# A change to a kernel

A Trainium2 kernel in Tile for eight cores. Each change is traced through the code before it is run; then its result is given, and at the end why.

## The inputs

From the reference program:

~~~python
D_MODEL = 1024
BATCH = 1
SEQ = 512
DEPTH = 2
CHUNK = 64
Q_BLOCK = 128
HEAD_DIM = 64
D_MIX = D_MODEL
A_HEADS = 6
A_LEFT_CHUNKS = 8
A_REL_MAX = 128
A_NUM_REL = CHUNK + A_REL_MAX
B_HEADS = 5
IDX_HEADS = 8
IDX_DIM = 32
TOPK_MAX = 256
C_HEADS = 5
C_Q_RANK = 384
C_KV_RANK = 256
C_NOPE = 64
C_ROPE = 32
C_V = 64
D_FF = 2816
ROPE_THETA = 10000.0
EPS = 1e-6
NEG = -1e30
A_W = A_HEADS * HEAD_DIM
B_W = B_HEADS * HEAD_DIM
C_W = C_HEADS * C_V
IN_SIZES = (A_W, A_W, A_W, B_W, B_W, B_W, IDX_HEADS * IDX_DIM, IDX_DIM, IDX_HEADS,
            C_Q_RANK, C_KV_RANK, C_ROPE)
D_IN = 3 * A_W + 3 * B_W + IDX_HEADS * IDX_DIM + IDX_DIM + IDX_HEADS + C_Q_RANK + C_KV_RANK + C_ROPE
kernel_name = "hybrid_streaming_chunkattn_dsa_mla_macaron"
_drawn_inputs = setup_float32
def setup_float32(seed: int = 0) -> dict:
    key = jax.random.key(0)
    ks = jax.random.split(key, 20)
    f32 = jnp.float32
    def nrm(k, shape, scale):
        return jax.random.normal(k, shape, f32) * scale
    def gain(k, n):
        return 1.0 + 0.02 * jax.random.normal(k, (DEPTH, n), f32)
    return {
        "x": jax.random.normal(ks[0], (BATCH, SEQ, D_MODEL), f32),
        "ffn1_norm": gain(ks[1], D_MODEL),
        "ffn1_w_gate": nrm(ks[2], (DEPTH, D_MODEL, D_FF), D_MODEL ** -0.5),
        "ffn1_w_up": nrm(ks[3], (DEPTH, D_MODEL, D_FF), D_MODEL ** -0.5),
        "ffn1_w_down": nrm(ks[4], (DEPTH, D_FF, D_MODEL), D_FF ** -0.5),
        "mix_norm": gain(ks[5], D_MODEL),
        "w_in": nrm(ks[6], (DEPTH, D_MODEL, D_IN), D_MODEL ** -0.5),
        "a_rel_bias": nrm(ks[7], (DEPTH, A_HEADS, A_NUM_REL), 0.1),
        "c_q_norm": gain(ks[8], C_Q_RANK),
        "c_kv_norm": gain(ks[9], C_KV_RANK),
        "c_w_uq": nrm(ks[10], (DEPTH, C_Q_RANK, C_HEADS * (C_NOPE + C_ROPE)), C_Q_RANK ** -0.5),
        "c_w_ukv": nrm(ks[11], (DEPTH, C_KV_RANK, C_HEADS * (C_NOPE + C_V)), C_KV_RANK ** -0.5),
        "w_out": nrm(ks[12], (DEPTH, D_MIX, D_MODEL), D_MIX ** -0.5),
        "ffn2_norm": gain(ks[13], D_MODEL),
        "ffn2_w_gate": nrm(ks[14], (DEPTH, D_MODEL, D_FF), D_MODEL ** -0.5),
        "ffn2_w_up": nrm(ks[15], (DEPTH, D_MODEL, D_FF), D_MODEL ** -0.5),
        "ffn2_w_down": nrm(ks[16], (DEPTH, D_FF, D_MODEL), D_FF ** -0.5),
        "final_norm": 1.0 + 0.02 * jax.random.normal(ks[17], (D_MODEL,), f32),
    }
def setup_float32(seed=0):
    import zlib
    import numpy as np
    out = dict(_drawn_inputs(seed))
    spreads = {}
    factors = {'ffn1_norm': 3.369,
     'mix_norm': 3.299,
     'a_rel_bias': 5.274,
     'c_q_norm': 8.0,
     'c_kv_norm': 8.0,
     'ffn2_norm': 4.291,
     'final_norm': 2.871}
    for name, (base, spread) in spreads.items():
        noise = np.random.default_rng([zlib.crc32(name.encode()), seed]).standard_normal(out[name].shape)
        drawn = base * np.exp(spread * noise) if base else spread * noise
        out[name] = __import__('jax').numpy.asarray(drawn.astype(out[name].dtype))
    for name, factor in factors.items():
        out[name] = (out[name] * factor).astype(out[name].dtype)
    return out
def setup_inputs():
    return {k: jnp.asarray(v).astype(jnp.bfloat16) for k, v in setup_float32(0).items()}
~~~

## The kernel

This version passes the check below. Parts that the changes do not touch are left out, as marked.

~~~python
import numpy as np
import ml_dtypes
import concourse.bass as bass
from concourse import mybir
F16 = mybir.dt.float16
F32 = mybir.dt.float32
BF = mybir.dt.bfloat16
ACT = mybir.ActivationFunctionType
ALU = mybir.AluOpType
AX = mybir.AxisListType
PSUM = bass.MemoryType.PSUM
G8 = [list(range(8))]
ALL = ("core_a", "core_b", "hbm")
EPS = 1e-6
NSTEP = 19
# ... lines 16 to 24 left out
def _tables():
# ... lines 26 to 59 left out
    t["cb"] = np.concatenate([np.eye(128, dtype=np.float32), jj, two, np.ones((128, 128), np.float32), msel], 1).astype(bf)
    t["p2"] = np.ascontiguousarray(np.broadcast_to(2.0 ** -np.arange(1, NSTEP + 2), (64, NSTEP + 1))).astype(np.float32)
# ... lines 62 to 71 left out
def kernel(tc, ins, outs):
    nc = tc.nc
    V, S, P, GP = nc.vector, nc.scalar, nc.tensor, nc.gpsimd
    tabs = {k: nc.inline_tensor(v, name="tab_" + k) for k, v in _tables().items()}
    from contextlib import ExitStack
    with ExitStack() as es:
        cpool = es.enter_context(tc.tile_pool(name="const", bufs=1))
        wpool = es.enter_context(tc.tile_pool(name="ffw", bufs=2))
        apool = es.enter_context(tc.tile_pool(name="atw", bufs=1))
        spool = es.enter_context(tc.tile_pool(name="sb", bufs=1))
        tpool = es.enter_context(tc.tile_pool(name="tmp", bufs=1))
        t2pool = es.enter_context(tc.tile_pool(name="tmp2", bufs=2))
        t3pool = es.enter_context(tc.tile_pool(name="tmp3", bufs=3))
        fpool = es.enter_context(tc.tile_pool(name="tmpf", bufs=5))
        ps = es.enter_context(tc.tile_pool(name="ps", bufs=6, space=PSUM))
        pm = es.enter_context(tc.tile_pool(name="pm", bufs=2, space=PSUM))
        def acc():
            return ps.tile([128, 512], F32, name="acc")
# ... lines 90 to 103 stand in the diff
        for nm in ("ffn1_norm", "mix_norm", "ffn2_norm", "c_q_norm", "c_kv_norm", "final_norm"):
            src = ins[nm]
            if nm == "final_norm":
                v = src[:].rearrange("(t p) -> t p", p=128)
            else:
                v = src[:, :].rearrange("l (t p) -> (l t) p", p=128)
            n = v.shape[0]
            S.dma_start(out=gst[row:row + n, :], in_=v)
            goff[nm] = (row, n // 2 if nm != "final_norm" else n)
            row += n
        cf = cpool.tile([128, 448], F32, name="cf")
        GP.dma_start(out=cf[:], in_=tabs["cf"][:, :])
        r64, r32, ii2, onef = cf[:, 0:128], cf[:, 128:256], cf[:, 256:320], cf[:, 320:448]
        idh = cpool.tile([128, 128], F16, name="idh")
# ... lines 118 to 122 left out
        def later(out, in_):
            pend.append((out, in_))
        def pump(n, after=None):
            for i in range(min(n, len(pend))):
                out, in_ = pend.pop(0)
                d = nc.sync.dma_start(out=out, in_=in_)
                if after is not None:
                    tc.add_manual_dep(d.ins, after.ins.name, DEP, reason="prefetch window")
                if len(issued) >= OUTST:
                    tc.add_manual_dep(d.ins, issued[-OUTST].ins.name, DEP, reason="few prefetches in flight")
                issued.append(d)
# ... lines 134 to 156 left out
        def plan_wo(l):
# ... lines 158 to 160 left out
            attw[l].append(wo)
        def repl_att(l):
            w, wt, uq, ukv = attw[l]
            wrep = apool.tile([128, 8, 2, 4, 32], BF, name="wrep")
            uqn = apool.tile([128, 3, 5, 64], BF, name="uqn")
            ukn = apool.tile([128, 2, 5, 64], BF, name="ukn")
            uqr = apool.tile([128, 3, 5, 4, 32], BF, name="uqr")
            for i, c in ((0, 2368), (1, 3048)):
                GP.tensor_copy(wrep[:, :, i, :, :], wt[:, :, c:c + 32].unsqueeze(2).to_broadcast([128, 8, 4, 32]))
            GP.tensor_copy(ukn[:], ukv[:].rearrange("p k (h c) -> p k h c", c=128)[:, :, :, 0:64])
            uqv = uq[:].rearrange("p k (h c) -> p k h c", c=96)
            GP.tensor_copy(uqn[:], uqv[:, :, :, 0:64])
            for k in range(3):
# ... lines 174 to 183 stand in the diff
        maskt = cpool.tile([128, 512], BF, name="maskt")
        nc.sync.dma_start(out=maskt[:], in_=tabs["mask"][bass.ds(pid, 1)].rearrange("o p a -> (o p) a"))
        toep = cpool.tile([96, 2, 576], BF, name="toep")
        nc.sync.dma_start(out=toep[:], in_=tabs["toep"][bass.ds(pid, 1)].rearrange("o p a b -> (o p) a b"))
        brow = cpool.tile([12, 192], BF, name="brow")
# ... lines 189 to 194 stand in the diff
        V.tensor_copy(gains[:], gps[:])
        def gain(nm, l):
            r0, n = goff[nm]
            return gains[:, r0 + l * n: r0 + (l + 1) * n]
        HI0 = spool.tile([128, 8, 512], BF, name="b0")
        LO0 = spool.tile([128, 8, 512], BF, name="b1")
        g0 = gain("ffn1_norm", 0)
        for k in range(8):
            tp = ps.tile([128, 512], BF, name="acc")
            for a in range(4):
                P.transpose(tp[:, a * 128:(a + 1) * 128], X4[:, a, k * 128:(k + 1) * 128], idb)
            S.activation(HI0[:, k, :], tp[:], ACT.Copy, scale=g0[:, k:k + 1])
            V.scalar_tensor_tensor(LO0[:, k, :], tp[:], g0[:, k:k + 1], HI0[:, k, :], op0=ALU.mult, op1=ALU.subtract)
        xT = spool.tile([128, 8, 64], F32, name="xT")
        def load_residual():
            xps = pm.tile([128, 8, 64], BF, name="sm")
            for k in range(8):
                P.transpose(xps[:, k, :], xtok[:, k * 128:(k + 1) * 128], idb[0:64, 0:64])
            V.tensor_copy(xT[:], xps[:])
            S.activation(sq[:], xT[:], ACT.Square)
        mhalf = cpool.tile([64, 2], F32, name="mhalf")
        GP.memset(mhalf[:], -0.5)
        mone = cpool.tile([128, 1], F32, name="mone")
        GP.memset(mone[:], -1.0)
        rv = cpool.tile([64, 1], F32, name="rv")
        GP.memset(rv[:], 1.0)
        GR = cpool.tile([128, 8, 64], F32, name="GR")
        sq = cpool.tile([128, 8, 64], F32, name="sq")
        QD = cpool.tile([128, 2, 8, 128], F16, name="QD")
        GP.memset(QD[:], 0.0)
        QI = cpool.tile([128, 2, 8, 64], F16, name="QI")
        GP.memset(QI[:], 0.0)
        XB = cpool.tile([128, 6, 64], F32, name="XB")
        GP.memset(XB[:], 0.0)
        bT = cpool.tile([96, 2, 12], BF, name="bT")
        edr = nc.dram_tensor("edr", [12, 576], BF)
        biases = {}
        def build_bias():
            bps = pm.tile([96, 2, 12], BF, name="sm")
            for i in range(2):
                P.transpose(bps[:, i, :], brow[:, i * 96:(i + 1) * 96], idb[0:12, 0:12])
            V.tensor_copy(bT[:], bps[:])
            ev = fpool.tile([12, 576], BF, name="f2k")
            for c0, c1 in ((0, 288), (288, 576)):
                p_ = sm()
# ... lines 240 to 243 left out
        def load_bias(l):
            bt = cpool.tile([128, 3, 512], BF, name="bias")
            base = edr[:, :]
            for t in range(3):
                for g in range(2):
                    hrow = l * 6 + 2 * t + g
                    src = bass.AP(base.tensor, hrow * 576, [[1, 64], [1, 512]])
# ... lines 251 to 253 left out
        PC = ((0, 5), (5, 8))
# ... lines 255 to 259 left out
        def exchange(*jobs):
            with tc.collective(replica_groups=G8, shared_outs=[j[0] for j in jobs], sems=len(jobs)) as cc:
                for (o, i, kw), sem in zip(jobs, cc.sems):
                    inc = cc.remote_dma_broadcast_einops(o, i, remote_sem=sem, **kw)
                    cc.wait_inc(sem, inc, acquire=[o])
        def warm(n, after=None):
            p_ = sm()
            if after is not None:
                P.matmul(p_[0:1, 0:1], lhsT=after, rhs=after, start=True, stop=True)
            for _ in range(n):
                P.matmul(p_[:], lhsT=idb, rhs=cb[:, 0:512], start=True, stop=True)
        AG = dict(repeat="R p c -> S p R c")
# ... lines 272 to 281 left out
                xg = fpool.tile([128, b_ - a, 64], F32, name="f2k")
# ... lines 283 to 286 left out
        def rs_a():
            p_ = sm()
            for k in range(8):
                P.matmul(p_[0:64, 0:1], lhsT=sq[:, k, :], rhs=onef[:, 0:1], start=(k == 0), stop=(k == 7))
            vv = tpool.tile([64, 2], F32, name="nv")
            V.tensor_scalar(vv[:, 0:1], p_[0:64, 0:1], 1.0 / 1024, EPS, op0=ALU.mult, op1=ALU.add)
            V.tensor_scalar(vv[:, 1:2], vv[:, 0:1], rv[:], None, op0=ALU.mult)
            pw_ = tpool.tile([64, 2], F32, name="nrs")
            GP.tensor_tensor(pw_[:], vv[:], mhalf[:], op=ALU.pow)
            V.reciprocal(rv[:], vv[:, 0:1])
            return pw_
        def rs_b(pw_, nxt):
            dr = tpool.tile([64, 2, 64], F32, name="ndr")
            for i in range(2):
                V.tensor_scalar(dr[:, i, :], ii2[0:64, :], pw_[:, i:i + 1], None, op0=ALU.mult)
            p2_ = sm()
            P.matmul(p2_[:, 0:128], lhsT=onef[0:64, :], rhs=dr[:], start=True, stop=True)
            rc = tpool.tile([128, 2, 64], F32, name="rc")
            V.tensor_copy(rc[:], p2_[:, 0:128].rearrange("p (a b) -> p a b", b=64))
            GP.tensor_tensor(GR[:], gain(*nxt).unsqueeze(2).to_broadcast([128, 8, 64]),
                             rc[:, 0, :].unsqueeze(1).to_broadcast([128, 8, 64]), op=ALU.mult)
            return rc
        def ffn(l, which, precise, nxt, nxt_precise, npre=0, mid=None):
            wg, wu, wd = ffw[l, which]
            MS = (128, 128, 96)
            if precise:
                rhs = [[HI0[:, k, :] for k in range(8)], [LO0[:, k, :] for k in range(8)]]
            else:
                ht = spool.tile([128, 4096], F16, name="b0")
                hi = state["hi"]
                warm(6)
                exchange(*[(flat3(piece(ht, pc)), hi[:, pc[0]:pc[1], :].rearrange("p a b -> p (a b)"), AG) for pc in PC])
                rhs = [[piece(ht, pc)[:, :, k - pc[0], :] for pc in PC for k in range(*pc)]]
            np_ = len(rhs)
            G, U, acts = [], [], []
            CBs = []
            def silu(f):
                M = MS[f]
                CB = CBs[0]
                gs = fpool.tile([128, 512], F32, name="f2k")
                V.tensor_tensor(gs[0:M, :], G[f][0:M, :], CB[0:M], op=ALU.mult)
                th = fpool.tile([128, 512], F32, name="f2k")
                S.activation(th[0:M, :], gs[0:M, :], ACT.Tanh, scale=0.5)
                us = fpool.tile([128, 512], F32, name="f2k")
                V.tensor_tensor(us[0:M, :], U[f][0:M, :], CB[0:M], op=ALU.mult)
                V.scalar_tensor_tensor(gs[0:M, :], th[0:M, :], 1.0, gs[0:M, :], op0=ALU.add, op1=ALU.mult)
                hi = spool.tile([128, 512], F16, name=f"ah{f}")
                if precise:
                    V.tensor_tensor(us[0:M, :], gs[0:M, :], us[0:M, :], op=ALU.mult)
                    S.copy(hi[0:M, :], us[0:M, :])
                    lo = spool.tile([128, 512], F16, name=f"al{f}")
                    V.tensor_tensor(lo[0:M, :], us[0:M, :], hi[0:M, :], op=ALU.subtract)
                    acts.append((hi, lo))
                else:
                    V.tensor_tensor(hi[0:M, :], gs[0:M, :], us[0:M, :], op=ALU.mult)
                    acts.append((hi,))
            def gates(f, ks, i):
                for w, o in ((wg, G[f]), (wu, U[f])):
                    for k in ks:
# ... lines 346 to 351 stand in the diff
                if precise:
# ... lines 353 to 376 stand in the diff
            def down(dt, fs):
                if dt not in ys:
                    ys[dt] = acc()
                y = ys[dt]
                for f in fs:
                    for j, a in enumerate(acts[f]):
                        P.matmul(y[:], lhsT=wd[0:MS[f], f, dt * 128:(dt + 1) * 128], rhs=a[0:MS[f], :],
                                 start=(f == 0 and j == 0), stop=(f == 2 and j == np_ - 1))
# ... lines 385 to 391 stand in the diff
                else:
                    V.tensor_copy(dst, yv)
                if precise:
                    V.tensor_tensor(piece(yp[1], pc)[:, :, dt - pc[0], :], yv, dst, op=ALU.subtract)
            for dt in range(4):
                down(dt, (0, 1))
            for dt in range(4):
                down(dt, (2,))
# ... lines 400 to 409 stand in the diff
                for i in range(np_):
                    v_ = flat3(piece(yr[i], pc))
                    for r in range(8):
                        P.matmul(y[:, 0:w_], lhsT=idh[:], rhs=v_[:, r, :], start=(n == 0), stop=(n == 8 * np_ - 1))
                        n += 1
                xv = xT[:, pc[0]:pc[1], :].rearrange("p a b -> p (a b)")
                V.scalar_tensor_tensor(xv, y[:, 0:w_], 0.25, xv, op0=ALU.mult, op1=ALU.add)
                norm_piece(pc)
        def attn(l, precise, nxt):
            w, wrep, uqn, uqr, ukn, ukv = attw[l]
            hs = [state["hi"]] + ([state["lo"]] if precise else [])
            nh = len(hs)
            bias = biases[l]
            def proj(out, col):
                n = 0
                for p_ in hs:
                    for k in range(8):
                        P.matmul(out, lhsT=col(w[k]) if not isinstance(col, int) else wrep[:, k, col].rearrange("p a b -> p (a b)"), rhs=p_[:, k, :], start=(n == 0), stop=(n == 8 * nh - 1))
                        n += 1
            def cols(a, n=128):
                return lambda t: t[:, a:a + n]
            def b64(v, n):
# ... lines 432 to 452 stand in the diff
                for p_ in hs:
                    for k in range(8):
                        P.matmul(pw[64 * g:64 * g + 64, 0:8], lhsT=p_[:, k, :], rhs=w[k][:, 2400:2408],
                                 start=(n == 0), stop=(n == 8 * nh - 1))
                        n += 1
            kts = spool.tile([128, 8, 64], F16, name="ah0")
            pA = acc()
            for i in (3, 4, 5):
                proj(pA[:, i * 64:(i + 1) * 64], cols(i * 128))
            cv = pw_[:, 1:2]
            cb_ = rc[:, 1, :]
            xi = fpool.tile([128, 4, 64], F32, name="f2k")
            V.tensor_tensor(xi[:], r64v(pI, 4), b64(cb_, 4), op=ALU.mult)
            t1, t2 = rot(xi[:], 4, r32, 2)
            cb8 = tpool.tile([128, 64], F32, name="cb8")
            GP.tensor_scalar(cb8[:], cb_, 0.125, None, op0=ALU.mult)
            iw = tpool.tile([128, 4], F32, name="iw")
            V.tensor_copy(iw[0:64, :], pw[0:64, 0:8:2])
            V.tensor_copy(iw[64:128, :], pw[64:128, 1:8:2])
            ri = fpool.tile([128, 4, 64], F32, name="f2k")
            V.tensor_tensor(ri[:], t1[:, 0:4, :], t2[:, 0:4, :], op=ALU.add)
            NI = 2 if precise else 1
            rh = spool.tile([128, 2, 4, 64], F16, name="al0")
            ksrc = spool.tile([128, 3, 64], F16, name="ksrc")
            S.copy(rh[:, 0], ri[:])
            S.copy(ksrc[:, 0:3:2, :], ri[:, 2:4, :])
            if precise:
                V.tensor_tensor(rh[:, 1], ri[:], rh[:, 0], op=ALU.subtract)
# ... lines 481 to 484 left out
            KX = spool.tile([128, 3072], F16, name="b2")
            KI = KX[:, 0:1536].rearrange("p (r a b) -> p r a b", r=8, a=3)
            KR = KI[:, :, 2, :]
            KL = KX[:, 1536:3072].rearrange("p (r b) -> p r b", r=8)
            exchange((KX[:, 0:1536].rearrange("p (r b) -> p r b", r=8), ksrc[:].rearrange("p a b -> p (a b)"), AG))
            for j in range(4):
                sl = slice(32 * j, 32 * j + 32)
# ... lines 492 to 502 left out
            for g in range(2):
                sl = slice(64 * g, 64 * g + 64)
# ... lines 505 to 511 left out
            KT = spool.tile([128, 4096], F16, name="b1")
            KTa = KT[:, 0:1536].rearrange("p (r b) -> p r b", r=8)
            KTb = KT[:, 1536:4096].rearrange("p (r b) -> p r b", r=8)
            KTav = KTa.rearrange("p r (t k) -> p r t k", k=64)
            KTbv = KTb.rearrange("p r (t k) -> p r t k", k=64)
            VT = spool.tile([128, 4, 1024], F16, name="b0")
            TV = dict(repeat="R (a b) c -> S (R a) b c", sizes=dict(a=16, b=4))
# ... lines 519 to 526 left out
                rlu = fpool.tile([128, 2, 512], F16, name="f2k")
# ... lines 528 to 539 left out
            rl.append(dots(3))
            wsum(2, rl[2])
            wsum(3, rl[3])
            def bisect():
                sS = spool.tile([64, 512], F32, name="CB")
                rmx = tpool.tile([64, 1], F32, name="rmx")
                lo_ = tpool.tile([64, NSTEP + 1], F32, name="lo_")
                b_ = tpool.tile([64, NSTEP + 1], F32, name="b_")
                g_ = tpool.tile([64, NSTEP + 1], F32, name="g_")
                V.tensor_reduce(rmx[:], pS[0:64, :], axis=AX.X, op=ALU.max)
                V.tensor_reduce(lo_[:, 0:1], pS[0:64, :], axis=AX.X, op=ALU.min)
                V.tensor_tensor(sS[:], pS[0:64, :], maskt[0:64, :], op=ALU.add)
                rng = tpool.tile([64, 1], F32, name="rng")
                V.tensor_tensor(rng[:], rmx[:], lo_[:, 0:1], op=ALU.subtract)
                st = tpool.tile([64, NSTEP + 1], F32, name="steps")
                V.tensor_scalar(st[:], p2[:], rng[:], None, op0=ALU.mult)
                mB = spool.tile([64, 512], BF, name="al1")
                cnt = tpool.tile([64, NSTEP], F32, name="cnt")
# ... lines 558 to 560 left out
                for i in range(NSTEP):
                    base, off = (col(lo_, 0), col(st, 0)) if i == 0 else (col(b_, i), col(g_, i - 1))
                    V.scalar_tensor_tensor(mB[:], sS[:], base, off.to_broadcast([64, 512]), op0=ALU.subtract, op1=ALU.is_ge,
                                           accum_out=col(cnt, i))
                    if i > 0:
                        V.tensor_scalar(col(lo_, i), col(lo_, i - 1), col(g_, i - 1), None, op0=ALU.add)
                    V.tensor_scalar(col(g_, i), col(cnt, i), 127.5, col(st, i), op0=ALU.is_ge, op1=ALU.mult)
                    if i + 1 < NSTEP:
                        V.tensor_scalar(col(b_, i + 1), col(lo_, i), col(st, i + 1), None, op0=ALU.add)
                    yield g_[:, i:i + 1]
                V.tensor_tensor(col(lo_, NSTEP), col(lo_, NSTEP - 1), col(g_, NSTEP - 1), op=ALU.add)
                V.tensor_scalar(mB[:], sS[:], col(lo_, NSTEP), -1e30, op0=ALU.is_lt, op1=ALU.mult)
                got.append(mB)
            gen = bisect()
            got = []
            def bis(n):
                r = None
                for _ in range(n):
# ... lines 579 to 596 stand in the diff
            def scores_mm(t, last=True):
                s_ = acc()
                mm = []
                if t < 3:
                    mm.append((jjb, bias[:, t, :]))
                kt = KTav[:, :, t, :] if t < 3 else KTbv[:, :, t - 3, :]
                mm.append((QD[:, 0, t, :], kt))
                if precise and t >= 5:
                    mm.append((QD[:, 1, t, :], kt))
                    mm.append((QD[:, 0, t, :], KLv[:, :, t - 5, :]))
                if t >= 5:
                    mm.append((qr[0:KRR, 2 * t - 10:2 * t - 8, :], KR[0:KRR, :, :]))
                    mm.append((msel[0:1, 0:128] if t == 5 else msel[0:1, 128:256], maskt[0:1, :]))
                for n, (a, b_) in enumerate(mm):
                    mi = P.matmul(s_[:], lhsT=a, rhs=b_, start=(n == 0), stop=(t not in (3, 4, 5) and n == len(mm) - 1))
                banks[t] = s_
                return mi
            def smax(t):
                s_ = banks[t]
                nmx = t3pool.tile([128, 1], F32, name="nmx")
                V.tensor_reduce(nmx[:], s_[:], axis=AX.X, op=ALU.max, negate=True)
                pr = t3pool.tile([128, 512], F16, name="pr")
                den = t3pool.tile([128, 1], F32, name="den")
                S.activation(pr[:], s_[:], ACT.Exp, bias=nmx[:], accum_out=den[:])
                return pr, den
            def diag(pr, den, fast=False):
                rd = t3pool.tile([128, 1], F32, name="rd")
                if fast:
                    V.reciprocal(rd[:], den[:])
                else:
                    GP.tensor_tensor(rd[:], den[:], mone[:], op=ALU.pow)
                dg = t3pool.tile([128, 128], F16, name="dg")
                (V if fast else GP).tensor_scalar(dg[:], idh[:], rd[:], None, op0=ALU.mult)
                return pr, dg
            def transp(pr, dg):
                pt = acc()
                for b_ in range(4):
                    P.matmul(pt[:, b_ * 128:(b_ + 1) * 128], lhsT=pr[:, b_::4], rhs=dg[:], start=True, stop=True)
                pts = t2pool.tile([128, 4, 128], F16, name="pts")
                S.copy(pts[:], pt[:].rearrange("p (a b) -> p a b", b=128))
                return pts
            def values(t, pts):
                po = sm()
                for g in range(2):
                    for b_ in range(4):
                        P.matmul(po[64 * g:64 * g + 64, 0:64], lhsT=VT[:, b_, (2 * t + g) * 64:(2 * t + g + 1) * 64],
                                 rhs=pts[:, b_, 64 * g:64 * g + 64], start=(b_ == 0), stop=(b_ == 3))
                S.copy(oT[:, t, :], po[:, 0:64])
            def cproj(out, nk, col, parts):
                n = 0
                for p_ in parts:
                    for k in range(nk):
                        P.matmul(out, lhsT=col(k), rhs=p_[:, k, :], start=(n == 0), stop=(n == len(parts) * nk - 1))
# ... lines 650 to 660 stand in the diff
            rs2 = tpool.tile([64, 2], F32, name="rs2")
            GP.tensor_tensor(rs2[:], vc2[:], mhalf[:], op=ALU.pow)
# ... lines 663 to 682 stand in the diff
                rb = b64(pb2[:, j * 64:j * 64 + 64], b_ - a)
                if precise:
                    V.tensor_tensor(xg[:, a:b_, :], xg[:, a:b_, :], rb, op=ALU.mult)
                    S.copy(ch[:, a:b_, :], xg[:, a:b_, :])
                    GP.tensor_tensor(cl[:, a:b_, :], xg[:, a:b_, :], ch[:, a:b_, :], op=ALU.subtract)
                else:
                    V.tensor_tensor(ch[:, a:b_, :], xg[:, a:b_, :], rb, op=ALU.mult)
# ... lines 690 to 731 stand in the diff
            for g in range(2):
                sl = slice(64 * g, 64 * g + 64)
                t0 = 0 if g == 1 else 1
# ... lines 735 to 752 stand in the diff
            GP.tensor_tensor(qr[:, 1:6, :], t1[:, 0:5, :], t2[:, 0:5, :], op=ALU.add)
            if precise:
# ... lines 755 to 787 stand in the diff
            def out_mm(tiles, pc):
                pO = acc()
                for dt in range(*pc):
                    for t in tiles:
                        P.matmul(pO[:, (dt - pc[0]) * 64:(dt - pc[0] + 1) * 64], lhsT=wo[:, t, dt * 128:(dt + 1) * 128], rhs=oT[:, t, :],
                                 start=(t == tiles[0]), stop=(t == tiles[-1]))
# ... lines 794 to 815 stand in the diff
                xv = xT[:, pc[0]:pc[1], :]
                V.tensor_tensor(xv, xv, r64v(pO, pc[1] - pc[0]), op=ALU.add)
                norm_piece(pc)
        plan_att(0)
        def mid0():
            build_bias()
            load_bias(0)
        ffn(0, "ffn1", True, ("mix_norm", 0), True, 18, mid0)
        repl_att(0)
        attn(0, True, ("ffn2_norm", 0))
        plan_ffn(1, "ffn1")
        plan_att(1)
        ffn(0, "ffn2", False, ("ffn1_norm", 1), False, 12)
# ... lines 829 to 832 left out
        yt = pm.tile([64, 8, 128], F16, name="sm")
        for k in range(8):
            P.transpose(yt[:, k, :], state["hi"][:, k, :], idh[:])
        pw_ = rs_a()
        yo = spool.tile([64, 1024], BF, name="tok")
        S.activation(yo[:], yt[:].rearrange("p a b -> p (a b)"), ACT.Copy, scale=pw_[:, 1:2])
        YO = spool.tile([128, 4, 1024], BF, name="b3")
        exchange((YO[:], yo[:], dict(repeat="R (a b) c -> S (R a) b c", sizes=dict(a=16, b=4))))
        nc.sync.dma_start(out=outs[0][0].rearrange("(p b) c -> p b c", b=4), in_=YO[:])
~~~

## The check

Each version is built for the chip and then run in the instruction-level simulator with its race detector on. The run must end, and the outputs must be finite and agree with the reference within bounds. A version can fail by a data race, a semaphore race, a deadlock, NaN or inf, wrong values, a read of memory that it has not written, or a refusal by the build. The simulator fills memory that was never written with NaN and refuses most reads of bytes that still belong to an earlier tile. Tile gives a tile its slot at its first write; tiles of one tag take their slots in the order in which the code first writes them, while other ready work may be reordered; a deadlock over slots is found when the kernel is built.

## Change 1, to the kernel above

~~~diff
--- before.py
+++ after.py
@@ -90,14 +90,14 @@
         def sm():
             return pm.tile([128, 512], F32, name="sm")
         es.enter_context(tc.manual_schedule(engines={mybir.EngineType.PE, mybir.EngineType.Activation, mybir.EngineType.DVE}))
-        pid = nc.sync.partition_id()
         cb = cpool.tile([128, 768], BF, name="cb")
-        GP.dma_start(out=cb[:], in_=tabs["cb"][:, :])
+        S.dma_start(out=cb[:], in_=tabs["cb"][:, :])
         idb, jjb, twob, oneb = (cb[:, i * 128:(i + 1) * 128] for i in range(4))
         msel = cb[:, 512:768]
         X4 = spool.tile([128, 4, 1024], BF, name="b2")
         for h in range(2):
             nc.sync.dma_start(out=X4[:, :, h * 512:(h + 1) * 512], in_=ins["x"][0, :, h * 512:(h + 1) * 512].rearrange("(a p) c -> p a c", p=128))
+        pid = nc.sync.partition_id()
         gst = cpool.tile([66, 128], BF, name="gst")
         goff = {}
         row = 0
@@ -174,10 +174,10 @@
                 GP.tensor_copy(uqr[:, k], uqv[:, k, :, 64:96].unsqueeze(2).to_broadcast([128, 5, 4, 32]))
             attw[l] = [w, wrep, uqn, uqr, ukn, ukv]
         plan_ffn(0, "ffn1")
-        pump(4)
+        pump(2)
         xtok = spool.tile([64, 1024], BF, name="tok")
         nc.sync.dma_start(out=xtok[:], in_=ins["x"][0, bass.ds(pid * 64, 64), :])
-        pump(2)
+        pump(4)
         nc.sync.dma_start(out=idh[:], in_=tabs["ch"][:, :])
         ropet = cpool.tile([128, 4, 64], F32, name="ropet")
         nc.sync.dma_start(out=ropet[:], in_=tabs["rope"][bass.ds(pid, 1)].rearrange("o p a b -> (o p) a b"))
@@ -189,6 +189,9 @@
         nc.sync.dma_start(out=brow[:], in_=ins["a_rel_bias"][:, :, :].rearrange("l h r -> (l h) r"))
         p2 = cpool.tile([64, NSTEP + 1], F32, name="p2")
         nc.sync.dma_start(out=p2[:], in_=tabs["p2"][:, :])
+        hot = cpool.tile([128, 1], F32, name="hot")
+        V.memset(hot[:], 0.0)
+        S.activation(hot[:], hot[:], ACT.Exp)
         gps = pm.tile([128, 66], BF, name="sm")
         P.transpose(gps[:], gst[:], idb[0:66, 0:66])
         gains = cpool.tile([128, 66], F32, name="gains")
@@ -346,6 +349,11 @@
                         mm = P.matmul(o[0:MS[f], :], lhsT=w[:, k, f * 128:f * 128 + MS[f]], rhs=rhs[i][k],
                                       start=(i == 0 and k == 0), stop=(i == np_ - 1 and k == 7))
                 return mm
+            if precise:
+                load_residual()
+            else:
+                pw_ = rs_a()
+                rc = rs_b(pw_, nxt)
             for f in range(3):
                 G.append(acc())
                 U.append(acc())
@@ -353,24 +361,25 @@
                     for k in range(8):
                         for i in range(2):
                             mm = gates(f, (k,), i)
+                        if f == 0 and k == 4:
+                            pw_ = rs_a()
+                    if f == 0:
+                        rc = rs_b(pw_, nxt)
                 else:
                     mm = gates(f, range(*PC[0]), 0)
                     mm = gates(f, range(*PC[1]), 0)
                 if f == 0:
-                    pump(npre, mm)
-                    if precise:
-                        load_residual()
-                    pw_ = rs_a()
-                if f == 1:
-                    rc = rs_b(pw_, nxt)
                     CBt = spool.tile([128, 8, 64], F32, name="CB")
                     exchange((CBt[:], rc[:, 1, :], AG))
                     CBs.append(CBt[:].rearrange("p r t -> p (r t)"))
+                    pump(npre, mm)
+                if f == 1:
                     if mid is not None:
                         mid()
                     silu(0)
             silu(1)
             silu(2)
+            pcs = ((0, 3), (3, 6), (6, 8)) if precise else PC
             yp = [spool.tile([128, 4096], F16, name=f"b{2 + i}") for i in range(np_)]
             yr = [spool.tile([128, 4096], F16, name=f"b{i}") for i in range(np_)]
             ys = {}
@@ -385,7 +394,7 @@
                 if 2 not in fs:
                     return
                 yv = y[:].rearrange("p (r t) -> p r t", r=8)
-                pc = PC[0] if dt < PC[0][1] else PC[1]
+                pc = [c_ for c_ in pcs if c_[0] <= dt < c_[1]][0]
                 dst = piece(yp[0], pc)[:, :, dt - pc[0], :]
                 if dt % 2 == 0 or precise:
                     S.copy(dst, yv)
@@ -400,10 +409,10 @@
             for dt in range(4, 8):
                 down(dt, (0, 1, 2))
             exchange(*[(flat3(piece(yr[i], pc)), flat3(piece(yp[i], pc)), dict(rearrange="R p S c -> S p R c"))
-                       for pc in PC for i in range(np_)])
+                       for pc in pcs for i in range(np_)])
             start_norm(nxt_precise)
             warm(4)
-            for pc in PC:
+            for pc in pcs:
                 y = sm()
                 n = 0
                 w_ = (pc[1] - pc[0]) * 64
@@ -432,21 +441,23 @@
                 return v.unsqueeze(1).to_broadcast([v.shape[0], n, 64])
             def r64v(p_, n):
                 return p_[:, 0:n * 64].rearrange("p (a b) -> p a b", b=64)
-            def rot(x, nt, rm, ci):
+            def rot(x, nt, rm, ci, defer=False):
                 p_ = sm()
                 P.matmul(p_[:, 0:nt * 64], lhsT=rm, rhs=x, start=True, stop=True)
                 t1 = fpool.tile([128, 8, 64], F32, name="f2k")
                 GP.tensor_tensor(t1[:, 0:nt, :], x, b64(ropet[:, ci, :], nt), op=ALU.mult)
-                t2 = fpool.tile([128, 8, 64], F32, name="f2k")
-                V.tensor_tensor(t2[:, 0:nt, :], r64v(p_, nt), b64(ropet[:, ci + 1, :], nt), op=ALU.mult)
-                return t1, t2
+                def second():
+                    t2 = fpool.tile([128, 8, 64], F32, name="f2k")
+                    V.tensor_tensor(t2[:, 0:nt, :], r64v(p_, nt), b64(ropet[:, ci + 1, :], nt), op=ALU.mult)
+                    return t1, t2
+                return second if defer else second()
             pw_ = rs_a()
             pI = acc()
             proj(pI[:, 0:64], cols(2112))
             proj(pI[:, 64:128], cols(2240))
+            rc = rs_b(pw_, nxt)
             proj(pI[:, 128:192], 0)
             proj(pI[:, 192:256], 1)
-            rc = rs_b(pw_, nxt)
             pw = acc()
             for g in range(2):
                 n = 0
@@ -579,18 +590,6 @@
                     r = next(gen, None)
                 return r
             bis(2)
-            pC = acc()
-            for i in range(2):
-                proj(pC[:, i * 64:(i + 1) * 64], cols(2792 + i * 128))
-            for i in range(3):
-                proj(pC[:, (2 + i) * 64:(3 + i) * 64], cols(2408 + i * 128))
-            xc = tpool.tile([128, 5, 64], F32, name="xc")
-            V.tensor_tensor(xc[:], r64v(pC, 5), b64(cb_, 5), op=ALU.mult)
-            sqc = fpool.tile([128, 5, 64], F32, name="f2k")
-            S.activation(sqc[:], xc[:], ACT.Square)
-            pB = acc()
-            for i, (a, n_) in enumerate(((1152, 128), (1280, 128), (1408, 64), (1472, 128), (1600, 128), (1728, 64))):
-                proj(pB[0:n_, i * 64:(i + 1) * 64], cols(a, n_))
             sc_, pt_ = {}, {}
             oT = spool.tile([128, 8, 64], F16, name="ah1")
             banks = {}
@@ -650,11 +649,23 @@
                         n += 1
             def hd(wt, h0, n_):
                 return lambda k: wt[:, k, h0:h0 + n_, :].rearrange("p h c -> p (h c)")
-            bis(1)
+            pC = acc()
+            for i in range(2):
+                proj(pC[:, i * 64:(i + 1) * 64], cols(2792 + i * 128))
+            for i in range(3):
+                proj(pC[:, (2 + i) * 64:(3 + i) * 64], cols(2408 + i * 128))
+            xc = tpool.tile([128, 5, 64], F32, name="xc")
+            V.tensor_tensor(xc[:], r64v(pC, 5), b64(cb_, 5), op=ALU.mult)
+            sqc = fpool.tile([128, 5, 64], F32, name="f2k")
+            S.activation(sqc[:], xc[:], ACT.Square)
+            scores_mm(0)
             pn = sm()
             for j, (a, b_) in enumerate(((0, 2), (2, 5))):
                 for k in range(a, b_):
                     P.matmul(pn[0:64, j:j + 1], lhsT=sqc[:, k, :], rhs=onef[:, 0:1], start=(k == a), stop=(k == b_ - 1))
+            bis(1)
+            sA = smax(0)
+            bis(1)
             vc2 = tpool.tile([64, 2], F32, name="vc2")
             V.tensor_scalar(vc2[:, 0:1], pn[0:64, 0:1], 1.0 / 256, EPS, op0=ALU.mult, op1=ALU.add)
             V.tensor_scalar(vc2[:, 1:2], pn[0:64, 1:2], 1.0 / 384, EPS, op0=ALU.mult, op1=ALU.add)
@@ -663,20 +674,28 @@
             xg = fpool.tile([128, 5, 64], F32, name="f2k")
             for nm, a, b_ in (("c_kv_norm", 0, 2), ("c_q_norm", 2, 5)):
                 GP.tensor_tensor(xg[:, a:b_, :], xc[:, a:b_, :], gain(nm, l).unsqueeze(2).to_broadcast([128, b_ - a, 64]), op=ALU.mult)
-            bis(1)
+            pB = acc()
+            for i, (a, n_) in enumerate(((1152, 128), (1280, 128), (1408, 64), (1472, 128), (1600, 128), (1728, 64))):
+                proj(pB[0:n_, i * 64:(i + 1) * 64], cols(a, n_))
+            scores_mm(1)
+            bis(1)
+            sB = smax(1)
+            dA = diag(*sA)
+            bis(1)
+            dr2 = tpool.tile([64, 2, 64], F32, name="dr2")
+            for i in range(2):
+                V.tensor_scalar(dr2[:, i, :], ii2[0:64, :], rs2[:, i:i + 1], None, op0=ALU.mult)
+            pb2 = sm()
+            P.matmul(pb2[:, 0:128], lhsT=onef[0:64, :], rhs=dr2[:], start=True, stop=True)
             pBv = r64v(pB, 6)
             V.tensor_tensor(XB[:, 0:2, :], pBv[:, 0:2, :], b64(cb8[:], 2), op=ALU.mult)
             V.tensor_tensor(XB[0:64, 2, :], pBv[0:64, 2, :], cb8[0:64], op=ALU.mult)
             V.tensor_tensor(XB[:, 3:5, :], pBv[:, 3:5, :], b64(cb_, 2), op=ALU.mult)
             V.tensor_tensor(XB[0:64, 5, :], pBv[0:64, 5, :], cb_[0:64], op=ALU.mult)
-            t1, t2 = rot(XB[:], 6, r64, 0)
-            scores_mm(0)
-            bis(1)
-            dr2 = tpool.tile([64, 2, 64], F32, name="dr2")
-            for i in range(2):
-                V.tensor_scalar(dr2[:, i, :], ii2[0:64, :], rs2[:, i:i + 1], None, op0=ALU.mult)
-            pb2 = sm()
-            P.matmul(pb2[:, 0:128], lhsT=onef[0:64, :], rhs=dr2[:], start=True, stop=True)
+            rb2 = rot(XB[:], 6, r64, 0, True)
+            bis(1)
+            pA_ = transp(*dA)
+            bis(1)
             ch = tpool.tile([128, 5, 64], F16, name="ch")
             cl = tpool.tile([128, 5, 64], F16, name="cl") if precise else None
             for j, (a, b_) in enumerate(((0, 2), (2, 5))):
@@ -690,42 +709,22 @@
             cparts = [ch] + ([cl] if precise else [])
             ckv = [c_[:, 0:2, :] for c_ in cparts]
             cq = [c_[:, 2:5, :] for c_ in cparts]
-            sA = smax(0)
-            bis(1)
-            for g in range(2):
-                sl = slice(64 * g, 64 * g + 64)
-                nt = 3 if g == 0 else 2
-                GP.tensor_tensor(kts[sl, 3:3 + nt, :], t1[sl, 3:3 + nt, :], t2[sl, 3:3 + nt, :], op=ALU.add)
-                GP.tensor_tensor(QD[sl, 0, 3:3 + nt, 64 * g:64 * g + 64], t1[sl, 0:nt, :], t2[sl, 0:nt, :], op=ALU.add)
-            pK = sm()
+            values(0, pA_)
+            pK = acc()
             cproj(pK[64:128, 0:64], 2, hd(ukn, 0, 1), ckv)
             cproj(pK[:, 64:128], 2, hd(ukn, 1, 2), ckv)
             cproj(pK[:, 128:192], 2, hd(ukn, 3, 2), ckv)
             pKv = r64v(pK, 3)
             S.copy(kts[64:128, 5, :], pKv[64:128, 0, :])
             S.copy(kts[:, 6:8, :], pKv[:, 1:3, :])
-            if precise:
-                klo = spool.tile([128, 3, 64], F16, name="klo")
-                GP.memset(klo[0:64, 0, :], 0.0)
-                V.tensor_tensor(klo[64:128, 0, :], pKv[64:128, 0, :], kts[64:128, 5, :], op=ALU.subtract)
-                V.tensor_tensor(klo[:, 1:3, :], pKv[:, 1:3, :], kts[:, 6:8, :], op=ALU.subtract)
             pv = sm()
             for k in range(2):
                 P.matmul(pv[0:64, 0:320], lhsT=ckv[0][:, k, :],
                          rhs=ukv[:, k, :].rearrange("p (h c) -> p h c", c=128)[:, :, 64:128], start=(k == 0), stop=(k == 1))
             vc = vs[:, 704:1024]
             S.copy(vc, pv[0:64, 0:320])
-            jobs = [(KTb, kts[:, 3:8, :].rearrange("p a b -> p (a b)"), AG)]
-            if precise:
-                jobs.append((KL, klo[:].rearrange("p a b -> p (a b)"), AG))
-                KLv = KL.rearrange("p r (t k) -> p r t k", k=64)
-            jobs.append((VT[:, :, 704:1024], vc, TV))
-            exchange(*jobs)
-            bis(1)
-            scores_mm(1)
-            dA = diag(*sA)
             sc = 96.0 ** -0.5
-            pQ = sm()
+            pQ = acc()
             cproj(pQ[64:128, 0:64], 3, hd(uqn, 0, 1), cq)
             cproj(pQ[:, 64:128], 3, hd(uqn, 1, 2), cq)
             cproj(pQ[:, 128:192], 3, hd(uqn, 3, 2), cq)
@@ -735,18 +734,49 @@
                 src = pQ[sl, t0 * 64:192].rearrange("p (a b) -> p a b", b=64)
                 dst = QD[sl, 0, 5 + t0:8, 64 * g:64 * g + 64]
                 S.activation(dst, src, ACT.Copy, scale=sc)
-                if precise:
-                    V.scalar_tensor_tensor(QD[sl, 1, 5 + t0:8, 64 * g:64 * g + 64], src, sc, dst, op0=ALU.mult, op1=ALU.subtract)
-            bis(1)
-            sB = smax(1)
             pR = sm()
             for h in range(5):
                 cproj(pR[:, h * 64:(h + 1) * 64], 3,
                       (lambda h_: lambda k: uqr[:, k, h_].rearrange("p a b -> p (a b)"))(h), cq)
             xr = fpool.tile([128, 5, 64], F32, name="f2k")
             S.activation(xr[:], r64v(pR, 5), ACT.Copy, scale=sc)
-            bis(1)
-            t1, t2 = rot(xr[:], 5, r32, 2)
+            t1, t2 = rb2()
+            for g in range(2):
+                sl = slice(64 * g, 64 * g + 64)
+                nt = 3 if g == 0 else 2
+                GP.tensor_tensor(kts[sl, 3:3 + nt, :], t1[sl, 3:3 + nt, :], t2[sl, 3:3 + nt, :], op=ALU.add)
+            bis(1)
+            if precise:
+                klo = spool.tile([128, 3, 64], F16, name="klo")
+                GP.memset(klo[0:64, 0, :], 0.0)
+                V.tensor_tensor(klo[64:128, 0, :], pKv[64:128, 0, :], kts[64:128, 5, :], op=ALU.subtract)
+                V.tensor_tensor(klo[:, 1:3, :], pKv[:, 1:3, :], kts[:, 6:8, :], op=ALU.subtract)
+            jobs = [(KTb, kts[:, 3:8, :].rearrange("p a b -> p (a b)"), AG)]
+            if precise:
+                jobs.append((KL, klo[:].rearrange("p a b -> p (a b)"), AG))
+                KLv = KL.rearrange("p r (t k) -> p r t k", k=64)
+            jobs.append((VT[:, :, 704:1024], vc, TV))
+            exchange(*jobs)
+            dB = diag(*sB)
+            for g in range(2):
+                sl = slice(64 * g, 64 * g + 64)
+                nt = 3 if g == 0 else 2
+                GP.tensor_tensor(QD[sl, 0, 3:3 + nt, 64 * g:64 * g + 64], t1[sl, 0:nt, :], t2[sl, 0:nt, :], op=ALU.add)
+            scores_mm(2)
+            pB_ = transp(*dB)
+            rr2 = rot(xr[:], 5, r32, 2, True)
+            bis(1)
+            if precise:
+                for g in range(2):
+                    sl = slice(64 * g, 64 * g + 64)
+                    t0 = 0 if g == 1 else 1
+                    V.scalar_tensor_tensor(QD[sl, 1, 5 + t0:8, 64 * g:64 * g + 64], pQ[sl, t0 * 64:192].rearrange("p (a b) -> p a b", b=64), sc,
+                                           QD[sl, 0, 5 + t0:8, 64 * g:64 * g + 64], op0=ALU.mult, op1=ALU.subtract)
+            bis(1)
+            sC = smax(2)
+            values(1, pB_)
+            bis(1)
+            t1, t2 = rr2()
             qr = spool.tile([128, 6, 64], F16, name="ah2")
             GP.memset(qr[:, 0, :], 0.0)
             KRR = 96 if precise else 32
@@ -755,33 +785,27 @@
                 rr = fpool.tile([128, 5, 64], F32, name="f2k")
                 GP.tensor_tensor(rr[32:64], t1[32:64, 0:5, :], t2[32:64, 0:5, :], op=ALU.add)
                 GP.tensor_tensor(qr[32:64, 1:6, :], rr[32:64], qr[32:64, 1:6, :], op=ALU.subtract)
-            pA_ = transp(*dA)
-            scores_mm(2)
-            dB = diag(*sB)
-            values(0, pA_)
-            bis(1)
-            sC = smax(2)
-            pB_ = transp(*dB)
             bis(1)
             dC = diag(*sC)
-            values(1, pB_)
+            bis(1)
             mi = scores_mm(6)
             plan_wo(l)
             plan_ffn(l, "ffn2")
             pump(10, mi)
-            bis(2)
             pC_ = transp(*dC)
             scores_mm(7)
+            bis(1)
+            values(2, pC_)
+            bis(1)
             sD = smax(6)
-            values(2, pC_)
+            bis(1)
+            sE = smax(7)
             dD = diag(*sD)
-            bis(1)
-            sE = smax(7)
             pD_ = transp(*dD)
-            dE = diag(*sE)
-            bis(1)
             for t in (3, 4, 5):
                 scores_mm(t)
+            bis(1)
+            dE = diag(*sE)
             values(6, pD_)
             pE_ = transp(*dE)
             values(7, pE_)
@@ -794,22 +818,24 @@
                 return pO
             wo = attw[l][-1]
             pO1 = out_mm((0, 1, 2, 6, 7), (0, 8))
-            while True:
-                r = bis(1)
-                if r is None:
-                    break
-                warm(2, r)
+            bis(NSTEP)
             mB = got[0]
-            V.tensor_tensor(xT[:], xT[:], r64v(pO1, 8), op=ALU.add)
             ss, ds = {}, {}
             for t in (3, 4, 5):
                 P.matmul(banks[t][:], lhsT=idb[0:64, :] if t == 5 else twob[0:64, :], rhs=mB[:], start=False, stop=True)
-            for t in (3, 4, 5):
-                ss[t] = smax(t)
-            for t in (3, 4, 5):
-                ds[t] = diag(*ss[t], True)
-                pts = transp(*ds[t])
-                values(t, pts)
+            ss[3] = smax(3)
+            ss[4] = smax(4)
+            ds[3] = diag(*ss[3], True)
+            ss[5] = smax(5)
+            ds[4] = diag(*ss[4], True)
+            ds[5] = diag(*ss[5], True)
+            V.tensor_tensor(xT[:], xT[:], r64v(pO1, 8), op=ALU.add)
+            pts3 = transp(*ds[3])
+            pts4 = transp(*ds[4])
+            values(3, pts3)
+            pts5 = transp(*ds[5])
+            values(4, pts4)
+            values(5, pts5)
             start_norm(False)
             for pc in PC:
                 pO = out_mm((3, 4, 5), pc)
~~~

### Trace

1. Inventory.
- Setup: `cb` moves to the Activation DMA queue, `pid` is read after the `X4` loads, the pumps become 2 and 4, and `hot` [128,1] is new.
- `ffn` head: `load_residual`, `rs_a` and `rs_b` come earlier (tags `nv`, `nrs`, `ndr`, `rc`, `sm`). The `CBt` exchange moves to f == 0.
- `ffn` tail: three pieces when precise, so six jobs and six semaphores.
- `rot`: optional deferred second half. `rs_b` moves before two projections.
- `attn`: `pC`, `pB`, scores, `smax`, `diag`, `transp`, `values` and exchange are reordered. `pK` and `pQ` go from `sm` (2 banks) to `acc` (6 banks).
- Tail: `bis(NSTEP)` replaces the loop with `warm`; tiles 3, 4, 5 are interleaved.

2. Setup. Does anything between the old and new `pid` lines use it? Only `cb` and the `X4` loads with fixed indices stand there; the first printed use is `bass.ds(pid * 64, 64)`, later. `cb` is BF on both sides (`.astype(bf)`), so there is no cast, and the Trainium skill's page on DMA allows a plain copy from ACT. `hot` is written by `V.memset` before the in-place Exp. Its growth is one tiny tile. The pump uses `min(n, len(pend))`, so 2 then 4 cannot overrun.

3. Precise `ffn` head. `load_residual()` reads `xtok` (DMA issued in setup) and writes `xT` and `sq`. `sq` is a closure name bound before `ffn(0, ...)` is called. The `rs_a` at f=0, k=4 reads `sq[:, k, :]`, all eight written by `S.activation(sq[:], xT[:], ...)`. Its matmul lands in an `sm` bank while G0 and U0 are open in `acc` banks; two live tiles have separate banks, so `start=True` does not clear the bits of the open groups.
`sm` count: `xps` ends at the xT copy and Square reads xT, the `rs_a` tile ends at vv, then `p2_` ends at rc. At most two are live.

4. Non-precise head. `rs_a` runs before the gates, while earlier it ran after f=0. Its `sq` comes from the previous `norm_piece` (partly left out). Is the old `GR` still wanted when `rs_b` rewrites it? The gates, `silu` and `down` do not read it; the next use is the norm after `down`. `rc` is bound before `exchange((CBt[:], rc[:, 1, :], AG))` in both branches. `mm` is bound before `pump(npre, mm)`. `CBs[0]` is set at f=0, before `silu(0)` at f=1. Tag `CB` was last held by `sS`, whose readers end inside `attn`, before this.

5. Three pieces. dt 0,1,2 go to (0,3), dt 3,4,5 to (3,6), dt 6,7 to (6,8). The list expression finds exactly one piece each time. Sender and receiver use the same `pcs`; widths are 192, 192, 128 columns and `w_` follows. The `n == 8 * np_ - 1` stop is 15, reached after 2 × 8 matmuls in each piece. `yp` pieces together cover all eight dt before the exchange. `piece`, `flat3` and most of `norm_piece` are left out; the printed `fpool.tile([128, b_ - a, 64])` sizes by the piece. Later `exchange` calls read `hi` by PC slices, which cover 0 to 8 regardless. `sems=len(jobs)` yields six; a limit on that number is not printed.

6. Deferred `rot`: could `sm` be exhausted? In order: `pn` ends at vc2. `pb2`, then the rot tile of XB: two live. No `sm` is taken until the xg loop has read `pb2`, which precedes `values(0, pA_)`. Then `po`, `pv`, `pR` in turn each take the other slot, and `S.copy(oT...)`, `S.copy(vc...)`, `S.activation(xr...)` release each before the next. `rb2()` then frees the rot tile. Next the rot tile of `xr` plus `po` of `values(1, ...)`: two, then `rr2()`. No allocation meets two tiles whose last read lies later, provided slots come from a free pool.

7. Tag `f2k`, five slots. Order of first writes: sqc, xg, t1 (XB), xr, t2, t1' (xr), t2', rr. The sixth, t1', takes a slot whose holder sqc ended at the `pn` matmuls. The seventh, t2', follows xg, which ended when ch and cl were made. The eighth, rr, needs t1, whose last readers are the `QD[sl, 0, 3:3 + nt, ...]` adds, printed before `rr2`. Each call of `rot` has its own t1 and p_, so rebinding `t1, t2` does not mix them.

8. `acc`, six banks. pC ends at xc; s0, pB, s1 are live up to smax(0), smax(1) and the XB writes. Then ptA, which ends at its pts copy. pK (to klo), pQ (to the QD low part), s2 and ptB: four. Later s6, ptC, s7, then ptD with s3, s4, s5, and s6 and s7 are read before that by `smax(6)` and `smax(7)`. Then ptE and pO1: at most s3, s4, s5, ptE, pO1. Tail: s3, s4, s5, pO1; smax releases the three before ptc tiles come, and pO1 ends at the xT add before `transp(*ds[3])`. No shortage arises.

9. Tmp tiles. `pr` has three slots in the order 0, 1, 2, 6, 7, 3, 4, 5. pr6 needs pr0 (read by transp A, earlier), pr7 needs pr1 (transp B, earlier), pr3 needs pr2 (transp C), pr4 needs pr6 (transp D), pr5 needs pr7 (transp E, before the tail). `dg` follows: dg5 is the third after dgE. `pts` has two: pts3, pts4, `values(3)`, then pts5. Each release is printed earlier.

10. Data order in `attn`. `kts` tiles 3:8: GP writes 3:6 on partitions 0–63 and 3:5 on 64–127; the S copies fill 64–127 of tile 5 and tiles 6, 7. All stand before the exchange. `klo` is fully written when precise: memset for 0:64 of tile 0, V for the rest. `QD[:, 1]` reads `QD[:, 0, 5 + t0:8]` after S wrote it, and stands before `scores_mm(6)`. `KLv` is bound when jobs are built, before t ≥ 5. `qr` is written before `scores_mm(6)` too. `values(0, pA_)` now precedes the exchange that fills `VT[:, :, 704:1024]`; it reads columns 0 to 128 of VT. The fill of those columns is in left-out lines before this point, and the later exchange touches disjoint columns.

11. New operands. `klo` and the `QD` low part each have one PSUM input, legal on VectorE by the Trainium skill's page on PSUM. The moved GP lines read only SBUF. `pK` and `pQ` in `acc` have the same [128, 512] F32 shape.

12. Bisection. The generator gives 20 yields, so 21 calls reach `got.append(mB)`. `bis(2)` and many single calls precede `bis(NSTEP)`, so the total exceeds 21; `next(gen, None)` tolerates the excess. `got[0]` exists. The masks add with `start=False, stop=True` onto banks s3, s4, s5, whose bits no other group clears, since each tile keeps its bank. The xT add of pO1 precedes both `start_norm` and the piece adds.

13. Circular waits. With PE, Activation and DVE kept in written order, each value is written earlier than it is read in that order, and steps 6 to 9 show each slot released earlier too. The removed `warm(2, r)` only read g_, and takes no needed wait with it.

14. Weighing. Nothing printed fails. The riskiest new access is the rot tile in `sm` held across `values`, `pv` and `pR`; the `S.copy` and `S.activation` lines after each close it. The remainder is hidden helpers with three pieces and six semaphores. The forecast is a pass.

Verdict before the run: it passes the check (chance of passing: 83 in 100).

### Result

The version passed the check.

## Why change 1 passed

A near version deadlocked:

~~~text
concourse.bass_interp.DeadlockException: Deadlock detected!
Tile sm_1291 (needed by I-1292, InstMatmult from kernel.py::722) is waiting for a slot of tag 'sm' (without tag= or offset=, a tile's tag is its name) of pool 'pm' (bufs=2); all of that tag's slots are held by sm_1239, sm_1276.
If the tiles on a line above must be live at the same time, raise bufs= for their tag or give some of them another tag.
Core 0, ins I-1293, InstMatmult from kernel.py::722 deadlocked waiting for instruction I-1292, InstMatmult from kernel.py::722 to start in instruction I-1293
[cut]
~~~

From that version to this one:

~~~diff
--- before.py
+++ after.py
@@ -711,5 +711,5 @@
             cq = [c_[:, 2:5, :] for c_ in cparts]
             values(0, pA_)
-            pK = sm()
+            pK = acc()
             cproj(pK[64:128, 0:64], 2, hd(ukn, 0, 1), ckv)
             cproj(pK[:, 64:128], 2, hd(ukn, 1, 2), ckv)
@@ -725,5 +725,5 @@
             S.copy(vc, pv[0:64, 0:320])
             sc = 96.0 ** -0.5
-            pQ = sm()
+            pQ = acc()
             cproj(pQ[64:128, 0:64], 3, hd(uqn, 0, 1), cq)
             cproj(pQ[:, 64:128], 3, hd(uqn, 1, 2), cq)
~~~

The easiest break was the `sm` pool of two banks in the precise layer. `rb2 = rot(XB[:], 6, r64, 0, True)` fills an `sm` tile that is read only at `t1, t2 = rb2()`. Between them `values`, `pv` and `pR` each need the other bank, and each is released by an Activation copy written before the next. What keeps this right is `pK = acc()`: in the precise layer `pK` is read until the `klo` subtractions, after `rb2()`. `pQ = acc()` does the same, since its low part is read later still.

The near version differs only in `sm()` on these two lines. Its message has an `sm` tile waiting while sm_1239 and sm_1276 hold both slots. Counted from the diff headers, line 722 is the `pv` matmul, so the waiter sm_1291 is `pv`, and its two matmuls are I-1292 and I-1293. The message gives no names for the held tiles, but the code does: before `pv`, only the deferred rot tile and `pK` are still to be read. Counting the precise layer's tiles and instructions on from sm_1239 as the rot tile gives 1276 for `pK` and 1291 for `pv`.

The loop then likely closes through `f2k`. The rot tile is freed by writing `t2`, whose slot comes after `xr` in first-write order, and `xr` needs `pR`, behind `pv` on the tensor engine. `pK` is freed only by `klo`, behind `t2` on VectorE. The two-bank limit and the late reads are in the code, the held slots in the message.

On a chip. No chip run of this version is shown, and a pass in the simulator leaves that open.

The trace in hindsight. The forecast was right. Step 6 decided it, with step 8's count of `pK` "(to klo)" and `pQ` among the six `acc` banks. Recounted, `pn`, `pb2`, the rot tile, `po`, `pv` and `pR` never need a third `sm` bank. Step 7's first-write order is also right and carries the likely link from `t2` to `xr`.

Step 13 is false in "only read g_": `warm(2, r)` also read `idb` and `cb[:, 0:512]` and wrote an `sm` tile. Its conclusion stands, since no wait that is needed went with it.

Step 4 is too broad in saying that tag `CB` was last held by `sS`. That holds for an `ffn` that follows `attn`. The plan and the `("ffn1_norm", 1)` argument show layer 1's first `ffn` following `ffn(0, "ffn2", ...)`, where the last holder is that call's `CBt`, whose `silu` readers also end earlier.

Steps 4, 5 and 10 rested partly on left-out lines: `norm_piece`, `piece`, a limit on `sems`, and the fill of `VT`. For these inputs the pass settles those doubts in the simulator, including six semaphores.

To carry over. When a PSUM read is deferred past other work, list every tile of that two-slot tag first written in between and find each one's last read. A tile also read after the deferred point, with a further tile of that tag first written after it and before that point, can go in a pool with spare banks, or have its last read put ahead of that further tile, where the reads that free the two slots both wait on work behind that further tile.
